# A change to a kernel

A Trainium2 kernel in raw Bass. Each change is traced through the code before it is run; then its result is given, and at the end why.

## The inputs

From the reference program:

~~~python
D_MODEL = 1024
BATCH = 1
SEQ = 256
DEPTH = 2
CHUNK = 64
POOL_WIDTH = D_MODEL // 4
POOL_WINDOWS = (2, 4, 8, 16)
POOL_GROUPS = len(POOL_WINDOWS)
POOL_GROUP_DIM = POOL_WIDTH // POOL_GROUPS
CONV_WIDTH = D_MODEL // 4
CONV_KERNEL = 31
ATTN_HEADS = 8
HEAD_DIM = 64
ATTN_WIDTH = ATTN_HEADS * HEAD_DIM
N_BRANCH = 3
Q_BLOCK = 128
D_FF = 2816
N_EXPERTS = 8
TOP_K = 2
D_FF_EXPERT = 3584
EPS = 1e-6
N_DENSE = (DEPTH + 1) // 2
N_MOE = DEPTH // 2
OFF_POOL = 0
OFF_CONV = OFF_POOL + POOL_WIDTH
OFF_Q = OFF_CONV + 2 * CONV_WIDTH
OFF_K = OFF_Q + ATTN_WIDTH
OFF_V = OFF_K + ATTN_WIDTH
OFF_F = OFF_V + ATTN_WIDTH
OFF_G = OFF_F + ATTN_HEADS
IN_COLS = OFF_G + N_BRANCH * D_MODEL
kernel_name = "hybrid_pool_conv_fox_moe_trunk"
_drawn_inputs = setup_inputs
def setup_inputs(seed: int = 0) -> dict:
    key = jax.random.key(seed)
    ks = jax.random.split(key, 32)
    L, D = DEPTH, D_MODEL
    nrm = lambda k, shape, fan_in: jax.random.normal(k, shape, jnp.float32) * (fan_in ** -0.5)
    gain = lambda k, shape: 1.0 + 0.05 * jax.random.normal(k, shape, jnp.float32)
    small = lambda k, shape: 0.02 * jax.random.normal(k, shape, jnp.float32)
    return {
        "x": jax.random.normal(ks[0], (BATCH, SEQ, D), jnp.float32),
        "g_mix": gain(ks[1], (L, D)),
        "w_in": nrm(ks[2], (L, D, IN_COLS), D),
        "b_gate": small(ks[3], (L, N_BRANCH * D)),
        "b_forget": jax.random.uniform(ks[4], (L, ATTN_HEADS), jnp.float32, 1.0, 6.0),
        "pool_w": nrm(ks[5], (L, POOL_GROUPS, POOL_GROUP_DIM, POOL_GROUP_DIM), POOL_GROUP_DIM),
        "pool_scale": gain(ks[6], (L, POOL_WIDTH)),
        "conv_w": nrm(ks[7], (L, CONV_KERNEL, CONV_WIDTH), CONV_KERNEL),
        "conv_b": small(ks[8], (L, CONV_WIDTH)),
        "conv_ln_g": gain(ks[9], (L, CONV_WIDTH)),
        "conv_ln_b": small(ks[10], (L, CONV_WIDTH)),
        "q_norm_g": gain(ks[11], (L, HEAD_DIM)),
        "k_norm_g": gain(ks[12], (L, HEAD_DIM)),
        "w_br_pool": nrm(ks[13], (L, POOL_WIDTH, D), POOL_WIDTH),
        "w_br_conv": nrm(ks[14], (L, CONV_WIDTH, D), CONV_WIDTH),
        "w_br_attn": nrm(ks[15], (L, ATTN_WIDTH, D), ATTN_WIDTH),
        "w_out": nrm(ks[16], (L, D, D), D),
        "g_ffn": gain(ks[17], (L, D)),
        "ffn_w1": nrm(ks[18], (N_DENSE, D, D_FF), D),
        "ffn_w3": nrm(ks[19], (N_DENSE, D, D_FF), D),
        "ffn_w2": nrm(ks[20], (N_DENSE, D_FF, D), D_FF),
        "router_w": nrm(ks[21], (N_MOE, D, N_EXPERTS), D),
        "exp_w1": nrm(ks[22], (N_MOE, N_EXPERTS, D, D_FF_EXPERT), D),
        "exp_w3": nrm(ks[23], (N_MOE, N_EXPERTS, D, D_FF_EXPERT), D),
        "exp_w2": nrm(ks[24], (N_MOE, N_EXPERTS, D_FF_EXPERT, D), D_FF_EXPERT),
    }
def setup_inputs(seed=0):
    import zlib
    import numpy as np
    out = dict(_drawn_inputs(seed))
    spreads = {}
    factors = {'b_gate': 2.678, 'conv_ln_b': 2.748, 'k_norm_g': 3.007}
    for name, (base, spread) in spreads.items():
        noise = np.random.default_rng([zlib.crc32(name.encode()), seed]).standard_normal(out[name].shape)
        drawn = base * np.exp(spread * noise) if base else spread * noise
        out[name] = __import__('jax').numpy.asarray(drawn.astype(out[name].dtype))
    for name, factor in factors.items():
        out[name] = (out[name] * factor).astype(out[name].dtype)
    return out
~~~

## The kernel

This version passes the check below. Parts that the changes do not touch are left out, as marked.

~~~python
from contextlib import ExitStack
import numpy as np
import concourse.bass as bass
from concourse import mybir
F32 = mybir.dt.float32
F32R = mybir.dt.float32r
I32 = mybir.dt.int32
U32 = mybir.dt.uint32
ALU = mybir.AluOpType
ACT = mybir.ActivationFunctionType
AX_X = mybir.AxisListType.X
P = 128
D = 1024
KC = D // P
S = 256
# ... lines 16 to 18 left out
HD = 64
# ... lines 20 to 23 left out
OFF_POOL, OFF_CONV, OFF_Q, OFF_K, OFF_V, OFF_F, OFF_G = 0, 256, 768, 1280, 1792, 2304, 2312
D_FF = 2816
# ... lines 26 to 30 left out
RING = 6
# ... lines 32 to 39 left out
P_V, P_CONV, P_Q, P_K, P_POOL, P_GATE, P_BRPOOL, P_BRCONV, P_BRATTN, P_OUT = 0, 2, 4, 6, 8, 9, 21, 22, 23, 25
MIX_PIECES = 29
DENSE_BLOCKS = D_FF // S
# ... lines 43 to 46 left out
BASE = [0, MIX_PIECES + DENSE_PIECES]
DENSE0 = MIX_PIECES
MOE0 = BASE[1] + MIX_PIECES
UNITS = 37
ACT_UNITS = [0, 1, 3, 8] + list(range(9, 21))
DVE_UNITS = [2, 4, 5, 6, 7] + list(range(21, 37))
UNIT_PIECE = list(range(21)) + [21] * 4 + [22] * 4 + [23] * 2 + [24] * 2 + list(range(25, 29))
UNIT_BANK = [0, 1, 2, 4, 5, 0, 1, 2, 4] + [u % 3 for u in range(9, UNITS)]
UNIT_BEFORE = [max((v for v in range(u) if UNIT_BANK[v] == UNIT_BANK[u]), default=None) for u in range(UNITS)]
UNIT_LAST = [u + 1 == UNITS or UNIT_PIECE[u + 1] != UNIT_PIECE[u] for u in range(UNITS)]
PARTS = UNIT_LAST.count(False)
GATHER_BANKS = (0, 5, 1, 6)
COMBINE_BANKS = (5, 4, 6, 7)
XG_BANKS, X_BANKS = (4, 5, 1, 2), (3, 6, 4, 3)
GROUPS = ((0, 0), (1, 0), (0, 1), (1, 1))
# ... lines 62 to 68 stand in the diff
    win = w_in[l].rearrange("(k p) n -> p k n", p=P)
    wout = w_out[l].rearrange("(k p) n -> p k n", p=P)
# ... lines 71 to 73 left out
    out = [(win[:, :, c:c + 256], KC) for c in columns]
# ... lines 75 to 79 left out
def trunk(nc, xt, consts, params, w_in, w_br_pool, w_br_conv, w_br_attn, w_out,
          ffn_w1, ffn_w3, ffn_w2, exp_w1, exp_w3, exp_w2, out):
    with ExitStack() as ctx:
# ... lines 83 to 86 left out
        bank = [ctx.enter_context(nc.psum_tensor(f"bank{i}", [P, 512], F32)) for i in range(8)]
# ... lines 88 to 91 left out
        xT = sb("xT", [P, KC, S])
        hf = sb("h_full", [P, KC, S])
        wfH = sb("wf_high", [P, SMALL], F32R)
        wfL = sb("wf_low", [P, SMALL], F32R)
        hH = sb("h_high", [P, KC, S], F32R)
        hL = sb("h_low", [P, KC, S], F32R)
# ... lines 98 to 100 left out
        rinv = sb("rinv", [P, 512])
# ... lines 102 to 105 left out
        with ExitStack() as mix:
# ... lines 107 to 113 left out
            yH = mb("y_high", [P, 8, S], F32R)
            yL = mb("y_low", [P, 8, S], F32R)
# ... lines 116 to 128 left out
        attn = rt[:, S:2 * S], rinv[:, S:2 * S]
        qk = hf
        xgf = gate[:, 0:8, :]
        qsq = gate[:, 20:24, :].rearrange("p a b -> p (a b)").rearrange("p (u n) -> p u n", u=2)
        pt_ = gate[:, 18:20, :]
        pooled = gate[:, 16:18, :]
# ... lines 135 to 149 stand in the diff
        htH = sb("ht_high", [P, TT, D], F32R)
        htL = sb("ht_low", [P, TT, D], F32R)
        sb("fill_hg", [P, 16])
        hgH = sb("hg_high", [P, KC, P], F32R)
        hgL = sb("hg_low", [P, KC, P], F32R)
# ... lines 155 to 176 left out
        names = """const_in gains_in first_in first_high first_low high_done split_done used
            squares norm_stats norm_root norm_h h_high_done h_low_done norm_step norm_row norm_col xg_high xg_low xg_full
            f_logits f_soft nlf_zero rows_zero nlf_in consts_r head_rows bias_sum bias_high bias_low unit_part ln_taps unit_used_act unit_used_dve
            qk_sq qk_stats qk_root pool_in_ready pooled_ready pool_lin
# ... lines 181 to 187 stand in the diff
        s = {n: sem(n) for n in names}
        x_in = [sem(f"x_in{m}") for m in range(4)]
# ... lines 190 to 195 left out
        def fold(ap, k):
            return ap.rearrange("p (k n) -> p k n", k=k)
        def num(c, r):
            return c if isinstance(r, int) and r == 0 else r * RING + c
        def unit_ready(eng, l, u):
            if UNIT_LAST[u]:
                eng.wait_ge(s["used"], BASE[l] + UNIT_PIECE[u] + 1)
            else:
                eng.wait_ge(s["unit_part"], PARTS * l + UNIT_LAST[:u + 1].count(False))
        def x_ready(eng, nn, m):
            if nn == 0:
                eng.wait_ge(x_in[m], 16)
            elif nn == 2:
                eng.wait_ge(s["d_res"], m + 1)
            else:
                eng.wait_ge(s["unit_used_dve"], len(DVE_UNITS) * (nn // 2) + DVE_UNITS.index(33 + m) + 1)
        def load_piece(sp, c, r, src, k):
            if not (isinstance(r, int) and c < RING):
                sp.wait_ge(s["used"], num(c - RING + 1, r))
            sp.dma_start(fold(raw[c % RING][:], k), src).then_inc(raw_in[c % RING], 16)
        def split_high(act, c, r=0):
            act.wait_ge(raw_in[c % RING], 16 * (c // RING + 1) if isinstance(r, int) else r * 16 + 16 * (c // RING + 1))
            nc.scalar.activation(wh[c % RING][:], raw[c % RING][:], ACT.Copy).then_inc(s["high_done"], 1)
        def split_low(dve, c, r=0):
            dve.wait_ge(s["high_done"], num(c + 1, r))
            nc.vector.tensor_tensor(wl[c % RING][:], raw[c % RING][:], wh[c % RING][:].bitcast(F32),
                                    ALU.subtract).then_inc(s["split_done"], 1)
# ... lines 223 to 225 left out
        def products(pe, dst, terms, start=True, stop=True):
            for i, (lh, ll, rh, rl) in enumerate(terms):
                pe.matmul(dst, lh, rh, start=start and i == 0, stop=False)
                pe.matmul(dst, lh, rl, start=False, stop=False)
                last = pe.matmul(dst, ll, rh, start=False, stop=stop and i == len(terms) - 1)
            return last
        block = ctx.enter_context(nc.Block())
        @block.sync
        def _(sp):
            sp.dma_start(par[:, 0, 0:A_POOLW], params[:, 0, 0:A_POOLW]).then_inc(s["gains_in"], 16)
            for m in range(2):
                sp.dma_start(xT[:, 2 * m:2 * m + 2, :], xt[:, 2 * m:2 * m + 2, :]).then_inc(x_in[m], 16)
            first = w_in[0].rearrange("(k p) n -> p k n", p=P)[:, :, OFF_V:OFF_V + 256]
            sp.dma_start(fold(raw[0][:], KC)[:, 0:4, :], first[:, 0:4, :]).then_inc(s["first_in"], 16)
            for m in range(2, 4):
                sp.dma_start(xT[:, 2 * m:2 * m + 2, :], xt[:, 2 * m:2 * m + 2, :]).then_inc(x_in[m], 16)
            sp.dma_start(fold(raw[0][:], KC)[:, 4:8, :], first[:, 4:8, :]).then_inc(raw_in[0], 16)
# ... lines 243 to 245 left out
            for l in range(DEPTH):
                for n, (src, k) in enumerate(pieces_of_mixer(l, w_in, w_br_pool, w_br_conv, w_br_attn, w_out)):
                    if l or n:
                        load_piece(sp, BASE[l] + n, 0, src, k)
                    if l == 0 and n == 1:
                        sp.dma_start(par[:, 0, A_POOLW:], params[:, 0, A_POOLW:]).then_inc(s["par_in"], 16)
                        sp.dma_start(par[:, 1, :], params[:, 1, :]).then_inc(s["par_in"], 16)
                    if l == 0 and n == 2:
                        sp.dma_start(cst[:], consts).then_inc(s["const_in"], 16)
# ... lines 255 to 267 stand in the diff
            e2 = exp_w2[0].rearrange("e (b k p) n -> e b p k n", p=P, k=2)
            def job(j, e):
                one = bass.ds(e, 1)
                def up(c, w, kn, f0, n):
                    for k0 in range(0, KC, kn):
                        load_piece(sp, c, r0, w[one, :, k0:k0 + kn, f0:f0 + n].rearrange("e p k n -> (e p) k n"), kn)
                        c += 1
                    return c
# ... lines 276 to 288 left out
            sp.wait_ge(s["jobs_ready"], 1)
            njobs = sp.value_load(jobi[0:1, 12:13], min_val=EXPERTS, max_val=EXPERTS + EXTRA_JOBS)
            with sp.Fori(1, njobs) as j:
                job(j, sp.value_load(jobi[0:1, bass.ds(j, 1)], min_val=0, max_val=EXPERTS - 1))
            for q in range(4):
                sp.wait_ge(s["m_add"], njobs * 4 + (q + 1))
                t, c = q // 2, 512 * (q % 2)
                sp.dma_start(out[0, t * P:t * P + P, c:c + 512], xacc[:, t, c:c + 512]).then_inc(s["stored"], 16)
            sp.wait_ge(s["stored"], 64)
# ... lines 298 to 307 stand in the diff
                nc.gpsimd.memset(crow[64:P, :].bitcast(F32), 0.0).then_inc(s["rows_zero"], 1)
                for m in range(4):
                    pool.wait_ge(s["unit_used_dve"], len(DVE_UNITS) * l + DVE_UNITS.index(25 + m) + 1)
                    dst = hf[:, 2 * m:2 * m + 2, :]
# ... lines 312 to 320 left out
        def _(act):
# ... lines 322 to 329 stand in the diff
            def x_scaled(nn, m):
                x_ready(act, nn, m)
                for k in (2 * m, 2 * m + 1):
# ... lines 333 to 341 stand in the diff
            def small_params(l):
# ... lines 343 to 345 left out
            def norm(nn, ahead=()):
                act.wait_ge(s["norm_stats"], nn + 1)
                nc.scalar.activation(rt[:, 0:S], bank[3][:, 0:S], ACT.Sqrt, bias=A(0, A_EPS),
                                     scale=1.0 / D).then_inc(s["norm_root"], 1)
                for c in ahead:
                    split_high(act, c)
                for g in range(4):
                    act.wait_ge(s["norm_h"], 8 * nn + 2 * g + 2)
                    nc.scalar.activation(hH[:, 2 * g:2 * g + 2, :], hf[:, 2 * g:2 * g + 2, :],
# ... lines 355 to 361 stand in the diff
                    unit_ready(act, l, u)
                    for m in range(2):
                        g = 2 * (u - P_GATE) + m
                        ins = nc.scalar.activation(gate[:, g, :], bank[UNIT_BANK[u]][:, m * S:m * S + S], ACT.Tanh,
                                                   bias=half[:, g:g + 1], scale=0.5)
                    ins.then_inc(s["unit_used_act"], 1)
# ... lines 368 to 372 left out
                def attn_high(c):
                    act.wait_ge(s["values_copied"], 4 * l + c + 1)
                    nc.scalar.activation(yH[:, 4 + c, :], attn[c % 2], ACT.Copy).then_inc(s["y_high_done"], 1)
# ... lines 376 to 379 left out
                for n in range(3, MIX_PIECES):
# ... lines 381 to 401 left out
                    if n == 13:
                        act.wait_ge(s["pooled_ready"], l + 1)
                        nc.scalar.activation(pooled, fold(bank[3][:], 2), ACT.Copy).then_inc(s["pool_in_ready"], 1)
                    if n == 15:
                        act.wait_ge(s["y_full"], 2 * l + 1)
                        nc.scalar.activation(yH[:, 0:2, :], yf[:], ACT.Copy).then_inc(s["y_high_done"], 1)
# ... lines 408 to 416 left out
                    if n == 23:
                        act.wait_ge(s["ln_v"], 2 * l + 2)
                        nc.scalar.activation(cs[:], cv[:], ACT.Tanh, scale=0.5).then_inc(s["ln_th"], 1)
                        act.wait_ge(s["y_full"], 2 * l + 2)
# ... lines 421 to 426 stand in the diff
                        nc.scalar.activation(qsq[:, u % 2, :], bank[UNIT_BANK[u]][:], ACT.Square).then_inc(s["qk_sq"], 1)
                    split_high(act, b + n)
# ... lines 429 to 451 left out
                    if n == 11:
                        unit_ready(act, l, P_POOL)
                        nc.scalar.activation(pt_, fold(bank[UNIT_BANK[P_POOL]][:], 2), ACT.Copy).then_inc(s["unit_used_act"], 1)
# ... lines 455 to 461 stand in the diff
                    if n == 26:
# ... lines 463 to 474 stand in the diff
                        if m < 3:
# ... lines 476 to 499 stand in the diff
                act.wait_ge(s["norm_stats"], 4)
# ... lines 501 to 513 left out
                def gather_out(g, count):
                    act.wait_ge(s["m_gather"], count + g + 1)
                    dst = (hgH if g < 2 else hgL)[:, 4 * (g % 2):4 * (g % 2) + 4, :]
                    nc.scalar.activation(dst, fold(bank[GATHER_BANKS[g]][:], 4), ACT.Copy).then_inc(s["m_gout"], 1)
                def y_out(j):
                    act.wait_ge(s["used"], j * JOB_PIECES + MOE0)
# ... lines 520 to 526 left out
                def silu(up_done, a):
                    act.wait_ge(s["used"], up_done)
                    nc.scalar.activation(slE[:, 512 * a:512 * a + 512], bank[(0, 5)[a]][:], ACT.Silu).then_inc(s["m_silu"], 1)
# ... lines 530 to 569 left out
                with act.Fori(1, njobs) as j:
# ... lines 571 to 573 left out
            root_table()
# ... lines 575 to 589 stand in the diff
        def _(dve):
            steps = [0]
            def step(ins):
                ins.then_inc(s["dve_step"], 1)
                steps[0] += 1
            def stepped():
                dve.wait_ge(s["dve_step"], steps[0])
# ... lines 597 to 599 left out
            def norm(nn):
                dve.wait_ge(s["norm_root"], nn + 1)
                nc.vector.reciprocal(rinv[:, 0:S], rt[:, 0:S]).then_inc(s["norm_step"], 1)
                dve.wait_ge(s["norm_step"], nn + 1)
                def low(g):
                    dve.wait_ge(s["h_high_done"], 4 * nn + g + 1)
                    nc.vector.tensor_tensor(hL[:, 2 * g:2 * g + 2, :], hf[:, 2 * g:2 * g + 2, :],
                                            hH[:, 2 * g:2 * g + 2, :].bitcast(F32),
                                            ALU.subtract).then_inc(s["h_low_done"], 1)
                for k in range(KC):
                    if nn == 0 and k == 4:
                        small_low(0)
                    nc.vector.scalar_tensor_tensor(
                        out=hf[:, k, :], in0=xT[:, k, :], scalar=A(nn // 2, (A_GMIX, A_GFFN)[nn % 2] + k),
                        in1=rinv[:, 0:S], op0=ALU.mult, op1=ALU.mult).then_inc(s["norm_h"], 1)
                    if k >= 3 and k % 2:
# ... lines 616 to 622 stand in the diff
                        in1=yH[:, k, :].bitcast(F32), op0=ALU.mult, op1=ALU.subtract)
                ins.then_inc(s["xg_low"], 1)
# ... lines 625 to 632 stand in the diff
                dve.wait_ge(s["f_raw"], l + 1)
                nc.vector.tensor_copy(f8, bank[3][0:8, S:2 * S]).then_inc(s["f_copied"], 1)
# ... lines 635 to 655 left out
                def head_norm(h):
# ... lines 657 to 659 left out
                    for t, (a, z) in enumerate(((0, 128), (128, 384))):
                        nc.vector.tensor_scalar(prob[:, h % 2, a:z], prob[:, h % 2, a:z], pinv[:, h % 2, t:t + 1],
                                                None, ALU.mult).then_inc(s["prob_done"], 1)
                def branch(u):
                    br, m = divmod(u - 21, 4)
                    unit_ready(dve, l, u)
                    dst = hf[:, 2 * m:2 * m + 2, :]
                    g = gate[:, 8 * br + 2 * m:8 * br + 2 * m + 2, :]
                    to = dst if br == 0 else g
                    ins = nc.vector.scalar_tensor_tensor(out=to, in0=g, scalar=1.0, in1=fold(bank[UNIT_BANK[u]][:], 2),
                                                         op0=ALU.add, op1=ALU.mult)
                    ins.then_inc(s["unit_used_dve"], 1)
                    if br == 2:
                        dve.wait_ge(s["unit_used_dve"], len(DVE_UNITS) * l + DVE_UNITS.index(u) + 1)
                        dve.wait_ge(s["two_merged"], 4 * l + m + 1)
                        nc.vector.tensor_tensor(dst, dst, g, ALU.add).then_inc(s["merged"], 1)
                def residual(u):
# ... lines 677 to 684 left out
                    nc.vector.tensor_tensor(xT[:, 2 * m:2 * m + 2, :], xT[:, 2 * m:2 * m + 2, :],
                                            fold(bank[UNIT_BANK[u]][:], 2), ALU.add).then_inc(s["unit_used_dve"], 1)
# ... lines 687 to 696 left out
                for n in range(3, MIX_PIECES):
# ... lines 698 to 714 left out
                    if n == 20:
                        dve.wait_ge(s["ln_mean"], l + 1)
                        for c in range(CONVC):
                            nc.vector.scalar_tensor_tensor(out=cv[:, c, :], in0=bank[3][:, 0:S], scalar=-1.0 / 256,
                                                           in1=cv[:, c, :], op0=ALU.mult, op1=ALU.add).then_inc(s["ln_zc"], 1)
# ... lines 720 to 730 left out
                    if n == 23:
                        y_low_attn(2)
                        dve.wait_ge(s["ln_th"], l + 1)
                        step(nc.vector.scalar_tensor_tensor(out=cs[:], in0=cs[:], scalar=1.0, in1=cv[:],
                                                            op0=ALU.add, op1=ALU.mult))
                        stepped()
                        nc.vector.tensor_scalar(yf[:], cs[:], 0.5, None, ALU.mult).then_inc(s["y_full"], 1)
                        dve.wait_ge(s["y_high_done"], 6 * l + HIGH_ORDER[2])
# ... lines 739 to 747 stand in the diff
                    if n == 26:
                        branch(29)
                        branch(30)
# ... lines 751 to 756 left out
                    if n == 5:
# ... lines 758 to 762 left out
                        nc.vector.scalar_tensor_tensor(out=fg[:, 1, :], in0=fg[:, 0, :], scalar=-1.0, in1=fg[:, 0, :],
                                                       op0=ALU.mult, op1=ALU.max).then_inc(s["f_soft"], 1)
                        nc.vector.tensor_scalar(fg[:, 4, :], fg[:, 0, :], 0.0, None, ALU.min).then_inc(s["f_soft"], 1)
                    split_low(dve, b + n)
                    if n == 6:
# ... lines 768 to 770 left out
                        nc.vector.tensor_tensor(zp[:, :, PAD:], cs[:], fold(bank[UNIT_BANK[2]][:], 2),
                                                ALU.mult).then_inc(s["unit_used_dve"], 1)
                        dve.wait_ge(s["unit_used_dve"], len(DVE_UNITS) * l + 1)
                    if 8 <= n <= 11:
# ... lines 775 to 778 left out
                        nc.vector.scalar_tensor_tensor(
                            out=qk[:, 2 * (u - P_Q):2 * (u - P_Q) + 2, :], in0=fold(bank[UNIT_BANK[u]][:], 2),
                            scalar=A(l, A_QG if u < P_K else A_KG), in1=fold(rinv[:], 2),
                            op0=ALU.mult, op1=ALU.mult).then_inc(s["unit_used_dve"], 1)
# ... lines 783 to 793 left out
                        nc.vector.tensor_tensor(crow[32:64, :], bank[6][32:64, 0:384], crow[32:64, :].bitcast(F32),
                                                ALU.subtract).then_inc(s["bias_low"], 1)
# ... lines 796 to 828 stand in the diff
                for m in range(4):
                    if m < 3:
                        dve.wait_ge(s["d_y"], m + 1)
                    else:
                        dve.wait_ge(s["used"], BASE[1])
                    nc.vector.tensor_tensor(xT[:, 2 * m:2 * m + 2, :], xT[:, 2 * m:2 * m + 2, :], fold(bank[4 + m][:], 2),
                                            ALU.add).then_inc(s["d_res"], 1)
# ... lines 836 to 840 left out
                dve.wait_ge(s["d_res"], 4)
# ... lines 842 to 928 left out
            def make_perm(q, dst, j):
                for t in range(TT):
                    nc.vector.tensor_scalar(dst[:, t, :], C(C_IOTA), jobs[:, 1, t, bass.ds(j, 1)], jobs[:, q, t, bass.ds(j, 1)],
                                            ALU.is_equal, ALU.mult).then_inc(s["m_perm"], 1)
# ... lines 933 to 936 left out
            def experts():
# ... lines 938 to 941 left out
                def mult(count, up_done, a):
                    dve.wait_ge(s["used"], up_done)
                    dve.wait_ge(s["m_silu"], count)
                    nc.vector.tensor_tensor(guE[:, 512 * a:512 * a + 512], slE[:, 512 * a:512 * a + 512], bank[(1, 6)[a]][:],
                                            ALU.mult).then_inc(s["m_mult"], 1)
# ... lines 947 to 958 left out
                def job(j):
# ... lines 960 to 969 left out
                    for i in range(WIDE):
# ... lines 971 to 986 left out
                        if i == 1:
                            make_perm(0, perm, j + 1)
                            make_perm(0, permC, j)
                            nc.vector.tensor_copy(gcol[:].unsqueeze(2), jobs[:, 2, :, bass.ds(j, 1)]).then_inc(s["m_gate"], 1)
# ... lines 991 to 1010 left out
            for m in range(4):
# ... lines 1012 to 1016 left out
                x_scaled_low(0, m)
            dve.wait_ge(s["high_done"], 1)
# ... lines 1019 to 1024 stand in the diff
                mixer(l)
                dense() if l == 0 else experts()
        @block.tensor
        def _(pe):
            def norm_stats(nn, m):
                pe.wait_ge(s["squares"], 4 * nn + m + 1)
                for k in (2 * m, 2 * m + 1):
                    ins = pe.matmul(bank[3][:, 0:S], ones[:], hf[:, k, :], start=k == 0, stop=k == KC - 1)
                if m == 3:
                    ins.then_inc(s["norm_stats"], 1)
            def small_h(dst, at, nn):
                terms = []
                for k in range(KC):
                    if k % 2 == 0:
                        pe.wait_ge(s["h_low_done"], 4 * nn + k // 2 + 1)
# ... lines 1040 to 1052 left out
            def channel_unit(l, u, H, L, act_h, act_l, columns, between=None):
                bank_free(l, u)
                K = H.shape[1]
                for m in range(2):
# ... lines 1057 to 1059 left out
                    for k in range(K):
                        ins = products(pe, bank[UNIT_BANK[u]][:, m * S:m * S + S], [
                            (H[:, k, c0:c0 + P], L[:, k, c0:c0 + P], act_h[:, k, :], act_l[:, k, :])],
                            start=k == 0, stop=k == K - 1)
# ... lines 1064 to 1070 stand in the diff
            def token_sums(m):
                pe.wait_ge(s["squares"], 12 + m + 1)
                for k in (2 * m, 2 * m + 1):
                    for t in range(TT):
                        ins = pe.matmul(bank[(3, 6)[t]][:, 0:1], hf[:, k, t * P:t * P + P], ones[:, 0:1],
# ... lines 1076 to 1090 left out
            def mixer(l):
                b = BASE[l]
                def values_first():
                    H, L = fold(wh[b % RING][:], KC), fold(wl[b % RING][:], KC)
                    dst = bank[0][:, 0:256], bank[5][:, 256:512]
# ... lines 1096 to 1102 stand in the diff
                        return ins
                    pe.wait_ge(*((s["split_done"], b + 1) if l else (s["first_low"], 1)))
                    for ks in (range(4), range(4, 6), range(6, KC)):
                        if 4 in ks:
# ... lines 1107 to 1109 left out
                    ins.then_inc(s["used"], 1)
# ... lines 1111 to 1186 left out
                for n in range(P_BRPOOL):
# ... lines 1188 to 1190 left out
                    H, L = take_piece(pe, b + n)
                    if n in (P_V + 1, P_POOL):
# ... lines 1193 to 1202 left out
                        ins.then_inc(s["used"], 1)
# ... lines 1204 to 1232 left out
                for n in range(P_BRPOOL, P_OUT):
                    first, K, units = {P_BRPOOL: (0, 2, 4), P_BRCONV: (2, 2, 4), P_BRATTN: (4, 4, 2), P_BRATTN + 1: (4, 4, 2)}[n]
                    need = {P_BRPOOL: LOW_ORDER[0], P_BRCONV: LOW_ORDER[2], P_BRATTN: 6, P_BRATTN + 1: 6}[n]
                    pe.wait_ge(s["y_low_done"], 6 * l + need)
                    H, L = take_piece(pe, b + n, 0, K)
# ... lines 1238 to 1240 left out
                for n in range(P_OUT, MIX_PIECES):
# ... lines 1242 to 1244 left out
                    H, L = take_piece(pe, b + n)
                    if n == P_OUT:
                        bank_free(l, u)
                        for k0 in (0, 4):
                            for m in range(2):
                                for k in range(k0, k0 + 4):
                                    if m == 0:
                                        part_ready(k)
                                    ins = products(pe, bank[(UNIT_BANK[u], 4)[m]][:, m * S:m * S + S], [
                                        (H[:, k, m * P:m * P + P], L[:, k, m * P:m * P + P], hH[:, k, :], hL[:, k, :])],
                                        start=k == 0, stop=k == KC - 1)
                        ins.then_inc(s["used"], 1)
                    else:
                        channel_unit(l, u, H, L, hH, hL, 0, routing_ahead if l and n == MIX_PIECES - 1 else None)
# ... lines 1259 to 1278 stand in the diff
                    H, L = take_piece(pe, c, r, 2)
                    pe.wait_ge(s["d_low"], count)
                    for m in range(KC):
                        ins = products(pe, bank[4 + m // 2][:, (m % 2) * S:(m % 2) * S + S], [
                            (H[:, k, m * P:m * P + P], L[:, k, m * P:m * P + P],
                             gh[:, k * S:k * S + S], gl[:, k * S:k * S + S]) for k in range(2)],
                            start=False, stop=stop and m % 2 == 1)
# ... lines 1286 to 1302 stand in the diff
                    logits(k)
# ... lines 1304 to 1306 left out
                token_sums(3).then_inc(s["norm_stats"], 1)
# ... lines 1308 to 1333 left out
                def up(c, r, banks, kn):
                    for k0 in range(0, KC, kn):
                        H, L = take_piece(pe, c, r, kn)
                        for a, b in enumerate(banks):
                            f = slice(512 * a, 512 * a + 512)
                            ins = products(pe, bank[b][:], [
                                (hgH[:, k0 + k, :], hgL[:, k0 + k, :], H[:, k, f], L[:, k, f]) for k in range(kn)],
                                start=k0 == 0, stop=k0 + kn == KC)
                        ins.then_inc(s["used"], 1)
                        c += 1
                    return c
# ... lines 1345 to 1351 left out
                def down(c, r, count, halves, start=False, stop=False):
                    for u in range(2 * halves):
                        pe.wait_ge(s["m_low"], count + u // 2)
                        H, L = take_piece(pe, c, r, 2)
# ... lines 1356 to 1360 left out
                        ins.then_inc(s["used"], 1)
# ... lines 1362 to 1441 left out
def layer_params(i, l):
# ... lines 1443 to 1459 left out
    for g in range(4):
        lo, at = HD * (g % 2), A_POOLW + P * (g // 2) + HD * (g % 2)
# ... lines 1462 to 1483 left out
~~~

## The check

Each version is built for the chip and then run in the instruction-level simulator with its race detector on. The run must end, and the outputs must be finite and agree with the reference within bounds. A version can fail by a data race, a semaphore race, a deadlock, NaN or inf, wrong values, a read of memory that it has not written, or a refusal by the build. The simulator fills memory that was never written with NaN and refuses most reads of bytes that still belong to an earlier tile.

## Change 1, to the kernel above

~~~diff
--- before.py
+++ after.py
@@ -62,7 +62,6 @@
 TURN_BANKS = (4, 7)
 TAPS_AT = {6: 6, 7: 6, 8: 1, 9: 1, 10: 2, 11: 2, 12: 6, 13: 5, 14: 5, 15: 4, 16: 5, 17: 4}
 TAPS_AHEAD = {12: 2, 13: 3, 14: 2, 15: 3, 16: 3, 17: 2}
-XG_TURN = {0: 0, 2: 1, 3: 2}
 HIGH_ORDER = {0: 1, 4: 2, 5: 3, 6: 4, 2: 5, 7: 6}
 LOW_ORDER = {0: 1, 4: 2, 5: 3, 6: 4, 2: 5, 7: 6}
 def pieces_of_mixer(l, w_in, w_br_pool, w_br_conv, w_br_attn, w_out):
@@ -135,15 +134,14 @@
         with ExitStack() as dense_:
             def db(name, shape, dt=F32):
                 return dense_.enter_context(nc.sbuf_tensor(name, shape, dt))
+            db("fill_first", [P, 4240])
+            gH = db("g_high", [P, 512], F32R)
+            gL = db("g_low", [P, 512], F32R)
+            gH2 = db("g_high_last", [P, 512], F32R)[:]
+            gL2 = db("g_low_last", [P, 512], F32R)[:]
             zero = db("zero", [P, 512], F32R)
             sl = db("sl", [P, 512])
             gu = db("gu", [P, 512])
-            db("fill_g", [P, 16])
-            gH = db("g_high", [P, 512], F32R)
-            gL = db("g_low", [P, 512], F32R)
-            db("fill_last", [P, 1664])
-            gH2 = db("g_high_last", [P, 512], F32R)[:]
-            gL2 = db("g_low_last", [P, 512], F32R)[:]
         slE = hf[:, 0:4, :].rearrange("p a b -> p (a b)")
         guE = hf[:, 4:8, :].rearrange("p a b -> p (a b)")
         sb("fill_ht", [P, 16])
@@ -181,7 +179,7 @@
             y_full y_high_done y_low_done ln_mean ln_zc ln_sq ln_var ln_root ln_v ln_th
             scores max_done exp_done prob_done prob_t prob_t_out pv values_copied two_merged merged merged_high merged_low
             dve_step act_step wf_high wf_low zeros par_in tables ones_set f_raw f_copied d_y
-            d_silu d_mult d_high d_low d_res
+            d_scaled d_silu d_mult d_high d_low d_res
             r_logits r_lg r_exp r_pick r_rank x_turned x_copied xg_turned ht_high ht_low
             m_silu m_mult m_t m_high m_low m_yhigh m_ylow m_gate m_gather m_gout m_perm m_permt m_ptout
             m_comb m_add jobs_ready stored""".split()
@@ -255,13 +253,16 @@
                 if l == 0:
                     load_piece(sp, DENSE0, 0, d1[:, :, 0:S], KC)
                     load_piece(sp, DENSE0 + 1, 0, d3[:, :, 0:S], KC)
-                    with sp.Fori(0, (DENSE_BLOCKS - 1) // 2) as i:
+                    def pair(i):
                         for u in range(2):
                             c = DENSE0 + 2 + 3 * u
                             at = bass.ds(i * (2 * S) + (u + 1) * S, S)
                             load_piece(sp, c, i, d1[:, :, at], KC)
                             load_piece(sp, c + 1, i, d3[:, :, at], KC)
                             load_piece(sp, c + 2, i, d2[bass.ds(i * 2 + u, 1)].rearrange("b p k n -> (b p) k n"), 2)
+                    pair(0)
+                    with sp.Fori(1, (DENSE_BLOCKS - 1) // 2) as i:
+                        pair(i)
                     load_piece(sp, DENSE0 + DENSE_PIECES - 1, 0, d2[DENSE_BLOCKS - 1], 2)
             e1 = exp_w1[0].rearrange("e (k p) n -> e p k n", p=P)
             e3 = exp_w3[0].rearrange("e (k p) n -> e p k n", p=P)
@@ -298,10 +299,6 @@
         @block.gpsimd
         def _(pool):
             for l in range(DEPTH):
-                for m in range(4):
-                    x_ready(pool, 2 * l, m)
-                    xm = xT[:, 2 * m:2 * m + 2, :]
-                    nc.gpsimd.tensor_tensor(hf[:, 2 * m:2 * m + 2, :], xm, xm, ALU.mult).then_inc(s["squares"], 1)
                 pool.wait_ge(s["f_soft"], 2 * l + 2)
                 nc.gpsimd.memset(nlf[:], 0.0).then_inc(s["nlf_zero"], 1)
                 pool.wait_ge(s["nlf_zero"], l + 1)
@@ -322,8 +319,6 @@
             def root_table():
                 nc.scalar.activation(warm, warm, ACT.Sqrt)
             def squares(nn, m):
-                if m == 0:
-                    root_table()
                 x_ready(act, nn, m)
                 nc.scalar.activation(hf[:, 2 * m:2 * m + 2, :], xT[:, 2 * m:2 * m + 2, :],
                                      ACT.Square).then_inc(s["squares"], 1)
@@ -333,9 +328,11 @@
                     ins = nc.scalar.activation(yH[:, k, :], xT[:, k, :], ACT.Copy,
                                                scale=A(nn // 2, (A_GMIX, A_GFFN)[nn % 2] + k))
                 ins.then_inc(s["xg_high"], 1)
-                if nn < 3:
+                if nn % 2 == 0:
                     return
                 squares(nn, m)
+                if nn == 1:
+                    return
                 for k in (2 * m, 2 * m + 1):
                     ins = nc.scalar.activation(xgf[:, k, :], xT[:, k, :], ACT.Copy, scale=A(1, A_GFFN + k))
                 ins.then_inc(s["xg_full"], 1)
@@ -355,7 +352,7 @@
                                          ACT.Copy).then_inc(s["h_high_done"], 1)
             def mixer(l):
                 b = BASE[l]
-                norm(2 * l, [] if l else [2])
+                norm(2 * l)
                 if l == 0:
                     act.wait_ge(s["const_in"], 16)
                 def gate_out(u):
@@ -421,6 +418,7 @@
                         nc.scalar.activation(yH[:, 2:4, :], yf[:], ACT.Copy).then_inc(s["y_high_done"], 1)
                         attn_out(3)
                         attn_high(3)
+                        gate_out(20)
                     if 7 <= n <= 10:
                         u = n - 3
                         unit_ready(act, l, u)
@@ -455,7 +453,7 @@
                     if n == 12:
                         act.wait_ge(s["bias_sum"], l + 1)
                         nc.scalar.activation(crow[0:64, :], bank[6][0:64, 0:384], ACT.Copy).then_inc(s["bias_high"], 1)
-                    if 12 <= n <= 23:
+                    if 12 <= n <= 22:
                         gate_out(n - 3)
                     if n in (17, 19, 21):
                         attn_out((n - 17) // 2)
@@ -463,12 +461,12 @@
                         for m in range(4):
                             merged_high(m)
                 if l == 0:
-                    squares(1, 0)
-                    squares(1, 1)
-                    split_high(act, b + MIX_PIECES)
-                    squares(1, 2)
-                    split_high(act, b + MIX_PIECES + 1)
-                    squares(1, 3)
+                    for m in range(4):
+                        x_scaled(1, m)
+                        if m < 3:
+                            split_high(act, DENSE0 + m)
+                    root_table()
+                    split_high(act, DENSE0 + 3)
                 else:
                     for m in range(4):
                         x_scaled(3, m)
@@ -476,24 +474,33 @@
                             split_high(act, MOE0 + m)
             def dense():
                 norm(1)
-                def block_steps(par_, before, last=False):
-                    act.wait_ge(s["used"], before * 3 + (DENSE0 + 2) - last)
-                    nc.scalar.activation(sl[:], bank[par_][:], ACT.Silu).then_inc(s["d_silu"], 1)
+                def block_steps(par_, before, last=False, first=False):
+                    if first:
+                        act.wait_ge(s["d_scaled"], 1)
+                        nc.scalar.activation(gu[:], sl[:], ACT.Silu).then_inc(s["d_silu"], 1)
+                    else:
+                        act.wait_ge(s["used"], before * 3 + (DENSE0 + 2) - last)
+                        nc.scalar.activation(sl[:], bank[par_][:], ACT.Silu).then_inc(s["d_silu"], 1)
                     act.wait_ge(s["d_mult"], before + 1)
                     nc.scalar.activation(gH2 if last else gH[:], gu[:], ACT.Copy).then_inc(s["d_high"], 1)
-                with act.Fori(0, (DENSE_BLOCKS - 1) // 2) as i:
+                def pair(i, first=False):
                     for u in range(2):
                         c = DENSE0 + 2 + 3 * u
-                        split_high(act, c, i)
-                        split_high(act, c + 1, i)
-                        block_steps(u, i * 2 + u)
+                        if not (first and u == 0):
+                            split_high(act, c, i)
+                            split_high(act, c + 1, i)
+                        block_steps(u, i * 2 + u, first=first and u == 0)
                         split_high(act, c + 2, i)
+                pair(0, first=True)
+                with act.Fori(1, (DENSE_BLOCKS - 1) // 2) as i:
+                    pair(i)
                 split_high(act, DENSE0 + DENSE_PIECES - 1)
                 block_steps(0, DENSE_BLOCKS - 1, last=True)
                 split_high(act, BASE[1])
                 split_high(act, BASE[1] + 1)
                 for m in range(4):
                     x_scaled(2, m)
+                    squares(2, m)
                 root_table()
                 split_high(act, BASE[1] + 2)
             def experts():
@@ -575,15 +582,20 @@
             act.wait_ge(s["gains_in"], 16)
             for m in range(2):
                 x_scaled(0, m)
+                squares(0, m)
             act.wait_ge(s["first_in"], 16)
             nc.scalar.activation(wh[0][:, 0:PIECE // 2], raw[0][:, 0:PIECE // 2], ACT.Copy).then_inc(s["first_high"], 1)
             for m in range(2, 4):
                 x_scaled(0, m)
             act.wait_ge(raw_in[0], 16)
             nc.scalar.activation(wh[0][:, PIECE // 2:], raw[0][:, PIECE // 2:], ACT.Copy).then_inc(s["high_done"], 1)
+            for m in range(2, 4):
+                squares(0, m)
             split_high(act, 1)
             for l in range(DEPTH):
                 small_params(l)
+                if l == 0:
+                    split_high(act, 2)
                 mixer(l)
                 dense() if l == 0 else experts()
         @block.vector
@@ -616,7 +628,7 @@
                         low(k // 2 - 1)
                 low(3)
             def x_scaled_low(nn, m):
-                dve.wait_ge(s["xg_high"], 4 * XG_TURN[nn] + m + 1)
+                dve.wait_ge(s["xg_high"], 4 * nn + m + 1)
                 for k in (2 * m, 2 * m + 1):
                     ins = nc.vector.scalar_tensor_tensor(
                         out=yL[:, k, :], in0=xT[:, k, :], scalar=A(nn // 2, (A_GMIX, A_GFFN)[nn % 2] + k),
@@ -625,8 +637,6 @@
             def mixer(l):
                 b = BASE[l]
                 norm(2 * l)
-                if l == 0:
-                    split_low(dve, 2)
                 dve.wait_ge(s["norm_row"], l + 1)
                 nc.vector.tensor_copy(rtok, bank[7][:, 0:TT]).then_inc(s["norm_col"], 1)
                 step(nc.vector.memset(zp[:, :, 0:PAD], 0.0))
@@ -739,9 +749,11 @@
                         nc.vector.tensor_tensor(yL[:, 2:4, :], yf[:], yH[:, 2:4, :].bitcast(F32),
                                                 ALU.subtract).then_inc(s["y_low_done"], 1)
                         y_low_attn(3)
+                        branch(21)
+                        branch(22)
                     if n == 24:
-                        for u in range(21, 25):
-                            branch(u)
+                        branch(23)
+                        branch(24)
                     if n == 25:
                         for u in range(25, 29):
                             branch(u)
@@ -796,33 +808,45 @@
                     run_taps(TAPS_AT.get(n, 0))
                 for m in range(4):
                     residual(33 + m)
-                    if l == 0 and m in (1, 2):
-                        split_low(dve, b + MIX_PIECES + m - 1)
-                    elif l:
-                        if m in (1, 2):
-                            split_low(dve, MOE0 + m - 1)
-                        x_scaled_low(3, m)
-                        if m == 3:
-                            split_low(dve, MOE0 + 2)
+                    if m in (1, 2):
+                        split_low(dve, (MOE0 if l else DENSE0) + m - 1)
+                    x_scaled_low(2 * l + 1, m)
+                    if m == 3:
+                        split_low(dve, (MOE0 if l else DENSE0) + 2)
                 dve.wait_ge(s["unit_used_dve"], len(DVE_UNITS) * (l + 1))
             def dense():
+                nc.vector.memset(zero[:].bitcast(F32), 0.0).then_inc(s["zeros"], 1)
                 norm(1)
-                nc.vector.memset(zero[:].bitcast(F32), 0.0).then_inc(s["zeros"], 1)
-                def block_steps(par_, before, last=False):
+                def block_steps(par_, before, last=False, first=False):
                     if last:
                         dve.wait_ge(s["d_low"], before)
-                    dve.wait_ge(s["d_silu"], before + 1)
-                    nc.vector.tensor_tensor(gu[:], sl[:], bank[2 + par_][:], ALU.mult).then_inc(s["d_mult"], 1)
+                    if first:
+                        both = rinv[:, 0:S].unsqueeze(1).to_broadcast([P, 2, S])
+                        dve.wait_ge(s["used"], DENSE0 + 1)
+                        nc.vector.tensor_tensor(fold(sl[:], 2), fold(bank[0][:], 2), both, ALU.mult).then_inc(s["d_scaled"], 1)
+                        split_low(dve, DENSE0 + 3)
+                        dve.wait_ge(s["d_silu"], 1)
+                        step(nc.vector.tensor_tensor(fold(gu[:], 2), fold(gu[:], 2), both, ALU.mult))
+                        stepped()
+                        dve.wait_ge(s["used"], DENSE0 + 2)
+                        nc.vector.tensor_tensor(gu[:], gu[:], bank[2][:], ALU.mult).then_inc(s["d_mult"], 1)
+                    else:
+                        dve.wait_ge(s["d_silu"], before + 1)
+                        nc.vector.tensor_tensor(gu[:], sl[:], bank[2 + par_][:], ALU.mult).then_inc(s["d_mult"], 1)
                     dve.wait_ge(s["d_high"], before + 1)
                     nc.vector.tensor_tensor(gL2 if last else gL[:], gu[:], (gH2 if last else gH[:]).bitcast(F32),
                                             ALU.subtract).then_inc(s["d_low"], 1)
-                with dve.Fori(0, (DENSE_BLOCKS - 1) // 2) as i:
+                def pair(i, first=False):
                     for u in range(2):
                         c = DENSE0 + 2 + 3 * u
-                        split_low(dve, c, i)
-                        split_low(dve, c + 1, i)
-                        block_steps(u, i * 2 + u)
+                        if not (first and u == 0):
+                            split_low(dve, c, i)
+                            split_low(dve, c + 1, i)
+                        block_steps(u, i * 2 + u, first=first and u == 0)
                         split_low(dve, c + 2, i)
+                pair(0, first=True)
+                with dve.Fori(1, (DENSE_BLOCKS - 1) // 2) as i:
+                    pair(i)
                 split_low(dve, DENSE0 + DENSE_PIECES - 1)
                 block_steps(0, DENSE_BLOCKS - 1, last=True)
                 split_low(dve, BASE[1])
@@ -1019,6 +1043,7 @@
             nc.vector.tensor_tensor(wl[0][:, PIECE // 2:], raw[0][:, PIECE // 2:], wh[0][:, PIECE // 2:].bitcast(F32),
                                     ALU.subtract).then_inc(s["split_done"], 1)
             split_low(dve, 1)
+            split_low(dve, 2)
             for l in range(DEPTH):
                 if l:
                     small_low(l)
@@ -1064,7 +1089,7 @@
                 ins.then_inc(s["used" if UNIT_LAST[u] else "unit_part"], 1)
             def logits(k):
                 if k % 2 == 0:
-                    pe.wait_ge(s["xg_low"], 4 * XG_TURN[3] + k // 2 + 1)
+                    pe.wait_ge(s["xg_low"], 12 + k // 2 + 1)
                 at = 64 + 8 * k
                 return products(pe, bank[7][:, S:2 * S], [
                     (wfH[:, at:at + P], wfL[:, at:at + P], yH[:, k, :], yL[:, k, :])], start=k == 0, stop=k == KC - 1)
@@ -1096,7 +1121,7 @@
                     def part(t, ks):
                         for k in ks:
                             if k % 2 == 0:
-                                pe.wait_ge(s["xg_low"], 4 * XG_TURN[2 * l] + k // 2 + 1)
+                                pe.wait_ge(s["xg_low"], 8 * l + k // 2 + 1)
                             at = slice(t * P, t * P + P)
                             ins = products(pe, dst[t], [(yH[:, k, at], yL[:, k, at], H[:, k, :], L[:, k, :])],
                                            start=k == 0, stop=k == KC - 1)
@@ -1259,20 +1284,23 @@
                     u += 1
                     if n > P_OUT and l == 0:
                         norm_stats(1, n - P_OUT - 1)
-                if l == 0:
-                    norm_stats(1, 3)
             def zero_bank(b):
                 return pe.matmul(bank[b][:], zero[:, 0:P], zero[:], start=True, stop=False)
             def dense():
-                def up(c, r, b, first=False):
+                def up(c, r, b, H_in=hH, L_in=hL, ahead=False):
                     H, L = take_piece(pe, c, r)
-                    for m in range(2):
-                        for k in range(KC):
-                            if first and m == 0 and k % 2 == 0:
-                                pe.wait_ge(s["h_low_done"], 4 + k // 2 + 1)
-                            ins = products(pe, bank[b][:, m * S:m * S + S], [
-                                (H[:, k, m * P:m * P + P], L[:, k, m * P:m * P + P], hH[:, k, :], hL[:, k, :])],
-                                start=k == 0, stop=k == KC - 1)
+                    for ks in ((range(6), range(6, KC)) if ahead else (range(KC),)):
+                        if ahead and 6 in ks:
+                            norm_stats(1, 3)
+                        for m in range(2):
+                            for k in ks:
+                                if ahead and m == 0 and k % 2 == 0:
+                                    pe.wait_ge(s["xg_low"], 4 + k // 2 + 1)
+                                if c == DENSE0 + 2 and isinstance(r, int) and m == 0 and k % 2 == 0:
+                                    pe.wait_ge(s["h_low_done"], 4 + k // 2 + 1)
+                                ins = products(pe, bank[b][:, m * S:m * S + S], [
+                                    (H[:, k, m * P:m * P + P], L[:, k, m * P:m * P + P], H_in[:, k, :], L_in[:, k, :])],
+                                    start=k == 0, stop=k == KC - 1)
                     ins.then_inc(s["used"], 1)
                 def down(c, r, count, stop=False):
                     gh, gl = (gH2, gL2) if stop else (gH, gL)
@@ -1286,17 +1314,20 @@
                         if stop and m in (1, 3, 5):
                             ins.then_inc(s["d_y"], 1)
                     ins.then_inc(s["used"], 1)
-                up(DENSE0, 0, 0, first=True)
-                up(DENSE0 + 1, 0, 2)
+                up(DENSE0, 0, 0, yH, yL, ahead=True)
+                up(DENSE0 + 1, 0, 2, yH, yL)
                 pe.wait_ge(s["zeros"], 1)
                 for m in range(4):
                     zero_bank(4 + m)
-                with pe.Fori(0, (DENSE_BLOCKS - 1) // 2) as i:
+                def pair(i):
                     for u in range(2):
                         c = DENSE0 + 2 + 3 * u
                         up(c, i, 1 - u)
                         up(c + 1, i, 3 - u)
                         down(c + 2, i, i * 2 + (u + 1))
+                pair(0)
+                with pe.Fori(1, (DENSE_BLOCKS - 1) // 2) as i:
+                    pair(i)
                 down(DENSE0 + DENSE_PIECES - 1, 0, DENSE_BLOCKS, stop=True)
             def experts():
                 for k in range(4, 6):
~~~

### Trace

1. Hunks in diff order.
- `XG_TURN` goes; `xg_high`/`xg_low` are counted by `4 * nn`.
- The dense scratch is laid out anew: `fill_first` of 4240 words, then `gH`, `gL`, `gH2`, `gL2`, `zero`, `sl`, `gu`.
- `d_scaled` is a new semaphore.
- SP, ACT, DVE and PE peel the first dense pair, and the loops run from 1.
- Pool loses its squares of `xT` into `hf`; ACT takes them over for nn 0 and 2.
- `root_table()` leaves `squares`; `x_scaled` now squares for odd nn.
- Piece 2's splits move ahead of `mixer(0)`.
- `gate_out(20)` moves into n == 23, and `branch(21)`, `branch(22)` move to n == 23.
- `x_scaled(1, m)` and `x_scaled_low(1, m)` now write `yH`, `yL` after each layer-0 residual.
- DVE's first block scales bank 0 by `rinv` before Silu, then scales again for bank 2.
- PE's `up(DENSE0, 0, 0, yH, yL, ahead=True)` starts on unnormalised input, with `norm_stats(1, 3)` inside it.

2. Counts of `xg_high` and `xg_low`. Each nn adds four, in the order 0, 1, 2, 3. `values_first` waits `8 * l + k // 2 + 1`: 1..4 for layer 0 and 9..12 for layer 1. `up` waits 5..8 and `logits` 13..16. These agree with the producers, subject to the nn = 2 caller of `x_scaled_low`, which lies in left-out lines.

3. Does `squares` still have one orderly producer? All sixteen increments now come from ACT, in the order nn 0, 1, 2, 3. For nn = 2, `squares(2, m)` writes `hf` after `x_ready`'s `wait_ge(s["d_res"], m + 1)`. DVE's reads of `hf` in `norm(1)` come before `d_res` on its in-order queue. On Pool, the removed waits were followed by `wait_ge(s["f_soft"], 2 * l + 2)`, a later event, so no later Pool access loses its order.

4. Can splitting piece 2 early deadlock? DVE's `split_low(dve, 2)` needs `high_done` 3, which ACT posts after `small_params(0)`. In the older order DVE's first blocking step in `norm(0)` already needed `norm_root`, also after `small_params(0)`. The slot is below RING, so its load needs no `used`. There is no cycle.

5. Does the scratch overlay touch `yH` or `yL`, which must now live into dense? In bytes, `fill_first` is 16960. The older layout put `gH2` at 3 × 2048 + 64 + 2 × 2048 + 6656 = 16960, and `gH2` was read by the last `down` while `x_scaled(2, m)` wrote `yH` from `d_res` 1 on. Now `gH` starts at 16960 and `gu` ends at 31296. Everything written in dense therefore lies at or above the offset where the older code put a buffer live beside `yH`. The mix declarations between are left out. The `zero` memset follows `x_scaled_low(1, 3)`, which waits for ACT's xg_high 8, and `residual(36)`, which waits for PE, so earlier users of those bytes are finished.

6. The first block's arithmetic. `sl` = bank 0 × `rinv`; `gu` = Silu(sl); `gu` × `rinv`, then × bank 2. That equals Silu(h·w1)·(h·w3), since `rinv` is per token along the free dimension. `step`/`stepped` orders the same-engine read of `gu`. Only one PSUM input occurs per DVE instruction. ACT's read of `sl` waits `d_scaled` 1.

7. The peeled loops. With r = 0 as an integer, `num` gives `c` and `split_high` gives `16 * (c // RING + 1)`, equal to the register form at i = 0. ACT and DVE skip splits of DENSE0+2 and DENSE0+3 in the first block because both were done earlier (`split_high(act, DENSE0 + 3)`, and `split_low(dve, DENSE0 + 3)` after `d_scaled`). The order 29, 30, 31, 32 is kept on both engines. The later trips, i = 1 and up, are unchanged.

8. Who last reads bank 0 before the early `up` writes it? `UNIT_BANK` is `u % 3` from u = 9, so units 33, 34, 35, 36 use banks 0, 1, 2, 0. The last output unit, 36, is in bank 0, and DVE's `residual(36)` reads `fold(bank[UNIT_BANK[u]][:], 2)`, all of bank 0. `up(DENSE0, 0, 0, ...)` writes bank 0 with `start=k == 0`.

9. What did PE wait for here in the older code? There was `norm_stats(1, 3)`, hence `squares` 8, hence ACT past `x_ready(1, 3)`, hence `unit_used_dve` for unit 36. Then came `h_low_done` 5, which follows DVE's `norm(1)`. Either one puts `residual(36)` before the first matmul.

10. What does PE wait for now? After unit 36's matmuls comes `norm_stats(1, 2)`, which waits `squares` 7. ACT posts that after `x_ready(1, 2)`, meaning unit 35 only. Then `take_piece` for DENSE0 = 29: its body is left out; the piece is ready at `split_done` 30, which DVE posts after `residual(34)`. Then k = 0 waits `xg_low` 5, k = 2 waits 6, k = 4 waits 7.

11. DVE's order by hand: `residual(33)`, xg_low 5, `residual(34)`, split 29, xg_low 6, `residual(35)`, split 30, xg_low 7, `residual(36)`, xg_low 8, split 31. All of 5, 6 and 7 come before `residual(36)`. Thus `range(6)` for both m, that is both halves of bank 0, can run with nothing ordering it after the read. Only `norm_stats(1, 3)`, placed at `if ahead and 6 in ks`, needs `squares` 8, and it stands after those matmuls.

12. Might another wait close it? `bank_free` is called in `channel_unit` and for `P_OUT`, but not in `up`, whose whole body is printed. `used` for unit 36 only tells DVE that the bank is full. `residual(36)` can start only once that has arrived, and PE is then free to go straight on. The read and the new write are near in time as well as unordered. The PSUM page of the Trainium skill says a TensorE write and a VectorE read in the same bank and quadrant at once raise a collision, with wrong data for the reader. Late, the residual would instead add gate products to `xT`.

13. Remaining places, briefly. Bank 2 for DENSE0+1 comes after `norm_stats(1, 3)`, so `residual(35)` is past. Bank 1 at DENSE0+2 waits `h_low_done`, also past. Bank 3 at DENSE0+3 is written after `h_low_done`, so after ACT's Sqrt read it. Zeroing banks 4 to 7 comes after `squares` 8 as well. `branch(21)` and `branch(22)` wait through `unit_ready`; their gates are among groups 0..3, filled well before.

14. Weighing. The one fault found is PE's write of bank 0 against DVE's read in `residual(36)`, with no chain of semaphores between them. It exists on every schedule as an unordered pair, so the race detector should meet it before any value is compared. The only reserve is an unseen line inside `take_piece`, a helper that takes a piece and not a bank. The forecast is a data race on bank 0.

Verdict before the run: it fails with a data race (chance of passing: 8 in 100).

### Result

The version failed with a data race.

~~~text
PsumBankConflict: PSUM bank conflict (core 0): DVE READ(bank0) and the earlier PE WRITE(bank0) both use PSUM bank 0, partitions 0-31, and nothing orders them: the earlier instruction is PE instruction #1550 and engine DVE is only synchronized with PE instructions through #1533.
Prior Instruction I-4953 :  PE Matmult out=[dt.float32@bank0_set:[[512, 128], [1, 256]]] in=[dt.float32r@y_high_set+1024:[[2048, 128], [1, 256]], dt.float32r@w_low5_set+1024:[[2048, 128], [1, 128]]] start_tensor_calc=False stop_tensor_calc=False tile_size=(128, 128) tile_position=(0, 0) 
Current Instruction I-2125 : DVE TensorTensor wait:S[used]>=29 out=[dt.float32@xT_set+1536:[[2048, 128], [1, 512]]] in=[dt.float32@xT_set+1536:[[2048, 128], [1, 512]], dt.float32@bank0_set:[[512, 128], [1, 512]]] op=AluOpType.add  update:S[unit_used_dve]++1
~~~

## Trying a fix

Steps 10 and 11 found this. PE's I-4953, with `y_high_set` and `w_low5_set` (29 % 6 = 5), is `up(DENSE0, 0, 0, yH, yL, ahead=True)`. DVE's I-2125, waiting `used` 29, is `residual(36)`. The early product needs a bank already released.

~~~diff
--- before.py
+++ after.py
@@ -824,5 +824,5 @@
                         both = rinv[:, 0:S].unsqueeze(1).to_broadcast([P, 2, S])
                         dve.wait_ge(s["used"], DENSE0 + 1)
-                        nc.vector.tensor_tensor(fold(sl[:], 2), fold(bank[0][:], 2), both, ALU.mult).then_inc(s["d_scaled"], 1)
+                        nc.vector.tensor_tensor(fold(sl[:], 2), fold(bank[2][:], 2), both, ALU.mult).then_inc(s["d_scaled"], 1)
                         split_low(dve, DENSE0 + 3)
                         dve.wait_ge(s["d_silu"], 1)
@@ -830,5 +830,5 @@
                         stepped()
                         dve.wait_ge(s["used"], DENSE0 + 2)
-                        nc.vector.tensor_tensor(gu[:], gu[:], bank[2][:], ALU.mult).then_inc(s["d_mult"], 1)
+                        nc.vector.tensor_tensor(gu[:], gu[:], bank[0][:], ALU.mult).then_inc(s["d_mult"], 1)
                     else:
                         dve.wait_ge(s["d_silu"], before + 1)
@@ -1315,6 +1315,6 @@
                             ins.then_inc(s["d_y"], 1)
                     ins.then_inc(s["used"], 1)
-                up(DENSE0, 0, 0, yH, yL, ahead=True)
-                up(DENSE0 + 1, 0, 2, yH, yL)
+                up(DENSE0, 0, 2, yH, yL, ahead=True)
+                up(DENSE0 + 1, 0, 0, yH, yL)
                 pe.wait_ge(s["zeros"], 1)
                 for m in range(4):
~~~

Bank 2 was last read by `residual(35)`, which `squares` 7 already covers before the early product. Bank 0 is now written after `norm_stats(1, 3)`, whose `squares` 8 covers `residual(36)`. Both DVE readers are swapped alike, and ACT reads neither bank in the first block. The next writes of banks 0 and 2 follow `down`, which waits `d_low` 1. No count changes. The remaining risk is a hidden fault in left-out lines, such as the scratch overlay. Chance of passing: 82 in 100.

The patched version stopped with an error in the simulator.

~~~text
RuntimeError: I-4957: start=True matmul into bank2 clears the has_written bits of its PSUM bank on partitions 0-127 while an accumulation group is still open there (no stop=True yet): that group's next start=False matmul would overwrite its partial sums instead of accumulating
~~~

### A second try, on top of the first

The first fault is gone: no conflict on bank 0 is reported, and one that it hid now shows. I-4957 is a `start=True` matmul into bank 2 while a group is open there. In `up` with `ahead=True`, the pass over `range(6)` leaves half m = 0 without its `stop`, which comes at k = 7. Then m = 1 starts at k = 0 in the same bank. That start clears the bits of all 2 KiB, so k = 6 of m = 0 would overwrite six summed terms. The line `for ks in ((range(6), range(6, KC)) if ahead ...` outside the m loop set it off, in bank 0 as well. `values_first` and `P_OUT` give the halves separate banks. Here another bank would need new waits, so each half must close before the next starts.

~~~diff
--- before.py
+++ after.py
@@ -1290,16 +1290,15 @@
                 def up(c, r, b, H_in=hH, L_in=hL, ahead=False):
                     H, L = take_piece(pe, c, r)
-                    for ks in ((range(6), range(6, KC)) if ahead else (range(KC),)):
-                        if ahead and 6 in ks:
-                            norm_stats(1, 3)
-                        for m in range(2):
-                            for k in ks:
-                                if ahead and m == 0 and k % 2 == 0:
-                                    pe.wait_ge(s["xg_low"], 4 + k // 2 + 1)
-                                if c == DENSE0 + 2 and isinstance(r, int) and m == 0 and k % 2 == 0:
-                                    pe.wait_ge(s["h_low_done"], 4 + k // 2 + 1)
-                                ins = products(pe, bank[b][:, m * S:m * S + S], [
-                                    (H[:, k, m * P:m * P + P], L[:, k, m * P:m * P + P], H_in[:, k, :], L_in[:, k, :])],
-                                    start=k == 0, stop=k == KC - 1)
+                    for m in range(2):
+                        for k in range(KC):
+                            if ahead and m == 0 and k == 6:
+                                norm_stats(1, 3)
+                            if ahead and m == 0 and k % 2 == 0:
+                                pe.wait_ge(s["xg_low"], 4 + k // 2 + 1)
+                            if c == DENSE0 + 2 and isinstance(r, int) and m == 0 and k % 2 == 0:
+                                pe.wait_ge(s["h_low_done"], 4 + k // 2 + 1)
+                            ins = products(pe, bank[b][:, m * S:m * S + S], [
+                                (H[:, k, m * P:m * P + P], L[:, k, m * P:m * P + P], H_in[:, k, :], L_in[:, k, :])],
+                                start=k == 0, stop=k == KC - 1)
                     ins.then_inc(s["used"], 1)
                 def down(c, r, count, stop=False):
~~~

Each half of bank 2 now runs k = 0 to 7 and stops before the other starts. `norm_stats(1, 3)` still stands before k = 6 and touches only bank 3, so six terms of m = 0 still run on unnormalised input ahead of it. The `xg_low` waits 5 to 8 and all counts stay, and neither `squares` 8 nor `xg_low` 8 depends on this product. Left-out lines or the new scratch layout could still hide a third fault, but that is less likely than a pass. Chance of passing: 86 in 100.

The patched version passed the check.

The run confirms both mends together: the early product in bank 2, and each half summed to its stop before the next starts. The patched version, not run on a chip, cures both faults. It gives up part of the overlap: terms 0 to 5 of m = 1 now stand behind `norm_stats(1, 3)`. The first try's forecast placed the remaining risk in "left-out lines"; the hidden fault was in the printed `up`. The second try's words "each half must close before the next starts" are stricter than the rule. The PSUM page of the Trainium skill also allows two open groups on disjoint columns of one bank, if only the first matmul issued there has start; that form was not tried here.

## Why change 1 failed

Two engines that touch one PSUM bank and quadrant need an order, whichever columns they use. The rule comes from the message and from the PSUM page of the Trainium skill, which says that on a chip an overlap raises `PSUM_COLLISION` and the reader mostly gets wrong data. Before the change, `squares` 8 and `h_low_done` 5 stood before the first write.

The second fault has its own rule from the same page. A start clears the written bits of the whole bank over the quadrants written, not of the columns addressed, and a later matmul without start overwrites where a bit is clear. Before the change each half ran k = 0 to 7 and stopped before the other started. On a chip this fault gives wrong sums and no error.

The trace in hindsight. The forecast of a data race on bank 0 was right and by the true cause: steps 8 to 11 decided it.

Step 6 is false for the program as written: "That equals Silu(h·w1)·(h·w3)". The algebra holds, but bank 0 would not have held the full product. Half m = 0 would have kept only k = 6 and 7. The race stopped the first run before this could show; the first try's run met it in bank 2, and the patched version mends it.

Steps 2, 5 and 10 leaned partly on left-out lines. The first message shows that nothing in `take_piece` orders the pair.

To carry over. When matmuls are moved ahead of a wait, find the last access by another engine to the target PSUM bank and quadrant, and the wait that still orders it. When two accumulation groups share a bank and quadrant, check that no matmul with start is issued there while the other group still has terms to add.
